# Output projection of the attention half: splitting w_out during heads 1 to 4 through a DRAM scratch, taking the last head's rows from SBUF, and starting the output tiles one step earlier

A Trainium2 kernel in raw Bass, reviewed for correctness before it was run.

## The reference

~~~python
import math
import jax, jax.numpy as jnp
from jax import lax
import numpy as np
D_MODEL = 1024
BATCH = 1
SEQ = 2048
DEPTH = 1
CHUNK = 64
Q_BLOCK = 128
N_MIXERS = 3
D_FF = 4 * D_MODEL
EPS = 1e-6
A_HEADS = 8
A_HEAD_DIM = D_MODEL // (2 * A_HEADS)
A_V_DIM = 2 * A_HEAD_DIM
POOL_WINDOWS = (2, 4, 8, 16)
POOL_GROUP = D_MODEL // len(POOL_WINDOWS)
C_HEADS = 8
C_HEAD_DIM = D_MODEL // C_HEADS
C_KV_HEADS = 2
IDX_HEADS = 8
IDX_DIM = 64
TOPK_MAX = 256
C_SPLIT_SIZES = (C_HEADS * C_HEAD_DIM, C_KV_HEADS * C_HEAD_DIM, C_KV_HEADS * C_HEAD_DIM,
                 IDX_HEADS * IDX_DIM, IDX_DIM, IDX_HEADS)
C_IN = sum(C_SPLIT_SIZES)
kernel_name = "hybrid_diffattn_pool_dsa_trunk"
def _n_layers_of(mixer):
    return len([i for i in range(DEPTH) if i % N_MIXERS == mixer])
def rms_norm(x, g):
    xf = x.astype(jnp.float32)
    y = xf * lax.rsqrt(jnp.mean(xf * xf, axis=-1, keepdims=True) + EPS)
    return (y * g.astype(jnp.float32)).astype(x.dtype)
def diff_attention(h, w_in, q_g, k_g, lq1, lk1, lq2, lk2, sub_g, w_out, lambda_init):
    B, S, _ = h.shape
    H, Dh = A_HEADS, A_HEAD_DIM
    q, k, v = jnp.split(h @ w_in, 3, axis=-1)
    q = rms_norm(q.reshape(B, S, H, 2, Dh), q_g)
    k = rms_norm(k.reshape(B, S, H, 2, Dh), k_g)
    v = v.reshape(B, S, H, A_V_DIM)
    f32 = jnp.float32
    lam = (jnp.exp(jnp.sum(lq1.astype(f32) * lk1.astype(f32)))
           - jnp.exp(jnp.sum(lq2.astype(f32) * lk2.astype(f32))) + lambda_init)
    nb = S // Q_BLOCK
    qb = q.reshape(B, nb, Q_BLOCK, H, 2, Dh).transpose(1, 0, 2, 3, 4, 5)
    key_chunk = jnp.arange(S) // CHUNK
    scale = Dh ** -0.5
    def block(args):
        qi, bi = args
        q_chunk = (bi * Q_BLOCK + jnp.arange(Q_BLOCK)) // CHUNK
        mask = key_chunk[None, :] <= q_chunk[:, None]
        s = jnp.einsum('bqhmd,bshmd->bhmqs', qi, k).astype(f32) * scale
        s = jnp.where(mask, s, -jnp.inf)
        p = jax.nn.softmax(s, axis=-1)
        pd = (p[:, :, 0] - lam * p[:, :, 1]).astype(v.dtype)
        return jnp.einsum('bhqs,bshe->bqhe', pd, v)
    o = lax.map(block, (qb, jnp.arange(nb)))
    o = o.transpose(1, 0, 2, 3, 4).reshape(B, S, H, A_V_DIM)
    o = rms_norm(o, sub_g) * (1.0 - lambda_init)
    return o.reshape(B, S, H * A_V_DIM) @ w_out
def pool_mixer(h, w_group, scale):
    B, S, D = h.shape
    hf = h.astype(jnp.float32)
    cs = jnp.pad(jnp.cumsum(hf, axis=1), ((0, 0), (1, 0), (0, 0)))
    t = jnp.arange(S)
    outs = []
    for g, w in enumerate(POOL_WINDOWS):
        c = cs[:, :, g * POOL_GROUP:(g + 1) * POOL_GROUP]
        prev = jnp.pad(c, ((0, 0), (w - 1, 0), (0, 0)))[:, :S]
        count = jnp.minimum(t + 1, w).astype(jnp.float32)
        mean = (c[:, 1:] - prev) / count[None, :, None]
        outs.append(mean - hf[:, :, g * POOL_GROUP:(g + 1) * POOL_GROUP])
    pooled = jnp.stack(outs, axis=2).astype(h.dtype)
    y = jnp.einsum('bsgc,gce->bsge', pooled, w_group).reshape(B, S, D)
    return y * scale
def dsa_attention(h, w_in, q_g, k_g, w_out):
    B, S, _ = h.shape
    H, G, Dh = C_HEADS, C_KV_HEADS, C_HEAD_DIM
    R = H // G
    f32 = jnp.float32
    offsets = list(np.cumsum(C_SPLIT_SIZES)[:-1])
    q, k, v, iq, ik, iw = jnp.split(h @ w_in, offsets, axis=-1)
    q = rms_norm(q.reshape(B, S, G, R, Dh), q_g)
    k = rms_norm(k.reshape(B, S, G, Dh), k_g)
    v = v.reshape(B, S, G, Dh)
    iq = iq.reshape(B, S, IDX_HEADS, IDX_DIM)
    iw = iw * (IDX_HEADS ** -0.5)
    topk = min(TOPK_MAX, S // 4)
    nb = S // Q_BLOCK
    qb = q.reshape(B, nb, Q_BLOCK, G, R, Dh).transpose(1, 0, 2, 3, 4, 5)
    iqb = iq.reshape(B, nb, Q_BLOCK, IDX_HEADS, IDX_DIM).transpose(1, 0, 2, 3, 4)
    iwb = iw.reshape(B, nb, Q_BLOCK, IDX_HEADS).transpose(1, 0, 2, 3)
    key_chunk = jnp.arange(S) // CHUNK
    def block(args):
        qi, iqi, iwi, bi = args
        q_chunk = (bi * Q_BLOCK + jnp.arange(Q_BLOCK)) // CHUNK
        admissible = key_chunk[None, :] <= q_chunk[:, None]
        logits = jnp.einsum('bqhd,bsd->bqhs', iqi, ik).astype(f32) * (IDX_DIM ** -0.5)
        score = jnp.einsum('bqh,bqhs->bqs', iwi.astype(f32), jax.nn.relu(logits))
        score = jnp.where(admissible[None], score, -jnp.inf)
        _, idx = lax.top_k(score, topk)
        valid = (idx // CHUNK) <= q_chunk[None, :, None]
        k_sel = jax.vmap(lambda kk, ii: kk[ii])(k, idx)
        v_sel = jax.vmap(lambda vv, ii: vv[ii])(v, idx)
        s = jnp.einsum('bqgrd,bqjgd->bqgrj', qi, k_sel).astype(f32) * (Dh ** -0.5)
        s = jnp.where(valid[:, :, None, None, :], s, -jnp.inf)
        p = jax.nn.softmax(s, axis=-1).astype(v.dtype)
        return jnp.einsum('bqgrj,bqjgd->bqgrd', p, v_sel)
    o = lax.map(block, (qb, iqb, iwb, jnp.arange(nb)))
    o = o.transpose(1, 0, 2, 3, 4, 5).reshape(B, S, H * Dh)
    return o @ w_out
def setup_inputs(seed: int = 0) -> dict:
    key = jax.random.key(seed)
    ks = jax.random.split(key, 24)
    f32 = jnp.float32
    nA, nB, nC = _n_layers_of(0), _n_layers_of(1), _n_layers_of(2)
    def w(k, shape, fan_in, gain=1.0):
        return jax.random.normal(k, shape, f32) * (gain * fan_in ** -0.5)
    def g(k, shape):
        return 1.0 + 0.02 * jax.random.normal(k, shape, f32)
    def lam(k, shape):
        return 0.1 * jax.random.normal(k, shape, f32)
    return {
        "x": jax.random.normal(ks[0], (BATCH, SEQ, D_MODEL), f32),
        "norm1_g": g(ks[1], (DEPTH, D_MODEL)),
        "norm2_g": g(ks[2], (DEPTH, D_MODEL)),
        "a_w_in": w(ks[3], (nA, D_MODEL, 3 * D_MODEL), D_MODEL),
        "a_q_norm_g": g(ks[4], (nA, A_HEAD_DIM)),
        "a_k_norm_g": g(ks[5], (nA, A_HEAD_DIM)),
        "a_lambda_q1": lam(ks[6], (nA, A_HEAD_DIM)),
        "a_lambda_k1": lam(ks[7], (nA, A_HEAD_DIM)),
        "a_lambda_q2": lam(ks[8], (nA, A_HEAD_DIM)),
        "a_lambda_k2": lam(ks[9], (nA, A_HEAD_DIM)),
        "a_subln_g": g(ks[10], (nA, A_V_DIM)),
        "a_w_out": w(ks[11], (nA, A_HEADS * A_V_DIM, D_MODEL), A_HEADS * A_V_DIM, 0.5),
        "b_w_group": w(ks[12], (nB, len(POOL_WINDOWS), POOL_GROUP, POOL_GROUP), POOL_GROUP),
        "b_scale": g(ks[13], (nB, D_MODEL)),
        "c_w_in": w(ks[14], (nC, D_MODEL, C_IN), D_MODEL),
        "c_q_norm_g": g(ks[15], (nC, C_HEAD_DIM)),
        "c_k_norm_g": g(ks[16], (nC, C_HEAD_DIM)),
        "c_w_out": w(ks[17], (nC, C_HEADS * C_HEAD_DIM, D_MODEL), C_HEADS * C_HEAD_DIM, 0.5),
        "mlp_w1": w(ks[18], (DEPTH, D_MODEL, D_FF), D_MODEL),
        "mlp_w2": w(ks[19], (DEPTH, D_FF, D_MODEL), D_FF, 0.5),
    }
def reference(x, norm1_g, norm2_g, a_w_in, a_q_norm_g, a_k_norm_g, a_lambda_q1, a_lambda_k1,
              a_lambda_q2, a_lambda_k2, a_subln_g, a_w_out, b_w_group, b_scale, c_w_in,
              c_q_norm_g, c_k_norm_g, c_w_out, mlp_w1, mlp_w2):
    h = x
    for i in range(DEPTH):
        m, j = i % N_MIXERS, i // N_MIXERS
        u = rms_norm(h, norm1_g[i])
        if m == 0:
            lambda_init = 0.8 - 0.6 * math.exp(-0.3 * i)
            y = diff_attention(u, a_w_in[j], a_q_norm_g[j], a_k_norm_g[j], a_lambda_q1[j],
                               a_lambda_k1[j], a_lambda_q2[j], a_lambda_k2[j], a_subln_g[j],
                               a_w_out[j], lambda_init)
        elif m == 1:
            y = pool_mixer(u, b_w_group[j], b_scale[j])
        else:
            y = dsa_attention(u, c_w_in[j], c_q_norm_g[j], c_k_norm_g[j], c_w_out[j])
        h = h + y
        u = rms_norm(h, norm2_g[i])
        h = h + jnp.square(jax.nn.relu(u @ mlp_w1[i])) @ mlp_w2[i]
    return h
_drawn_inputs = setup_inputs
def setup_inputs(seed=0):
    import zlib
    import numpy as np
    out = dict(_drawn_inputs(seed))
    spreads = {}
    factors = {'norm1_g': 3.651,
     'norm2_g': 4.854,
     'a_q_norm_g': 7.743,
     'a_k_norm_g': 6.673,
     'a_lambda_q1': 5.427,
     'a_lambda_k2': 8.0,
     'a_subln_g': 6.43}
    for name, (base, spread) in spreads.items():
        noise = np.random.default_rng([zlib.crc32(name.encode()), seed]).standard_normal(out[name].shape)
        drawn = base * np.exp(spread * noise) if base else spread * noise
        out[name] = __import__('jax').numpy.asarray(drawn.astype(out[name].dtype))
    for name, factor in factors.items():
        out[name] = (out[name] * factor).astype(out[name].dtype)
    return out
~~~

## The kernel before

This version passed the check below.

Parts that the change does not touch are left out, as marked.

~~~python
from contextlib import ExitStack
from dataclasses import dataclass
import concourse.bass as bass
from concourse import mybir
F32 = mybir.dt.float32
F32R = mybir.dt.float32r
BF16 = mybir.dt.bfloat16
ACT = mybir.ActivationFunctionType
ALU = mybir.AluOpType
AX = mybir.AxisListType
P = 128
S, D, DFF = 2048, 1024, 4096
H, DH = 8, 64
HD = 2 * DH
NT = S // P
KT = D // P
HALF = KT // 2
BANK = 512
TPB = BANK // P
EPS = 1e-6
SCALE = DH ** -0.5
LAMBDA_INIT = 0.2
MASKED = -1e30
US = 4
BIG = 8
OUT0 = 4
def banks_of(t):
    return t // TPB + 1
def bank_width(t, bank):
    return min(BANK, (t + 1) * P - bank * BANK)
def pieces_of(t, m):
    nb = banks_of(t)
    if nb == 1:
        return [(0, 1, 2 * m + t % 2)]
    if nb == 2:
# ... lines 36 to 39 left out
    return [(0, 2, 0), (2, 2, 2)]
def piece_keys(t, first, banks):
    return slice(first * BANK, min((first + banks) * BANK, (t + 1) * P))
def count_of(t):
# ... lines 44 to 49 left out
GROUPS = sum(banks_of(t) for t in range(NT))
PIECES = sum(count_of(t) for t in range(NT))
WIDE = sum(count_of(t) for t in range(NT) if count_of(t) > 1)
def split(a):
    return a // NT, a % NT
def group_count(a, n):
    h, t = split(a)
    return h * GROUPS + sum(banks_of(i) for i in range(t)) + n + 1
def groups_through(a):
    return group_count(a, banks_of(a % NT) - 1)
def piece_count(a, m, k):
# ... lines 61 to 79 left out
LAST_USERS = last_users()
def output_tile(h, j):
    return j - OUT0 if h == H - 1 else -2
def turn_order():
# ... lines 84 to 102 left out
TURNS = {what: i for i, what in enumerate(turn_order())}
TURN_LIST = list(TURNS)
CT = 8
CHUNKS = NT // CT
FT = 4
MADE = ("a11", "a12", "s3", "a22", "s2", "s4", "s1")
FACTORS = ("a11", "a12", "s2", "s1", "s3", "s4", "a22")
NP = len(FACTORS)
def made_with(t):
    return range(2) if t % 2 == 0 else range(2, NP)
def stage_places():
    used, order, places = {}, {}, {}
    for t in range(NT):
        if t < 3:
            group = (0, 1, 8, 9, 10)
        elif t < 7:
            group = (0, 1, 2, 3)
        elif t < NT - OUT0:
            group = (0, 1, 2, 3, 4, 5)
        elif t < NT - 2:
            group = (6, 7, 0, 1, 2, 3, 4, 5)
        elif t < NT - 1:
            group = (3, 5)
        else:
            group = (11, 12, 13, 14, 15)
        for o in made_with(t):
            place = group[order.get(group, 0) % len(group)]
            order[group] = order.get(group, 0) + 1
            places[t // 2, o] = place, used.get(place, 0)
            used[place] = used.get(place, 0) + 1
    return places, used
STAGE, STAGED = stage_places()
Y_STAGE = {11: (4, 0), 12: (6, 0), 13: (4, 1), 14: (6, 1), 15: (2, 1)}
Y_STAGED = {(0, 0): (), (0, 1): (15,), (1, 1): (13, 14), (1, 0): (11, 12)}
def staged_through(t, place):
    return sum(STAGE[i // 2, o][0] == place for i in range(t + 1) for o in made_with(i))
def attention_engines(nc, ctx, x, norm1_g, w_in, q_g, k_g, lambdas, w_out, sub_g, norm2_g, o_dram, u_dram,
                      h_dram, u_ops, at, banks, mlp):
    def sb(name, shape, dt=F32):
        return ctx.enter_context(nc.sbuf_tensor(name, shape, dt))
    def sem(name):
        return ctx.enter_context(nc.semaphore(name))
    u_ring = at("u_ring", [P, US, 2, KT, P], F32R, 0)
    q_hi = at("q_hi", [P, 2, S], F32R, 64)
    q_lo = at("q_lo", [P, 2, S], F32R, 80)
    k_s = [at("k_s0", [P, 2, S], F32R, 32), at("k_s1", [P, 2, S], F32R, 96)]
    v_s = [at("v_s0", [P, NT, 2 * HD], F32R, 48), at("v_s1", [P, NT, 2 * HD], F32R, 112)]
    p_all = at("p_all", [P, 3, S], F32, 128)
    p1 = p_all[:, 2, :]
    pt_hi = at("pt_hi", [P, 2, BANK], F32R, 152)
    pt_lo = at("pt_lo", [P, 2, BANK], F32R, 156)
    w_raw = at("w_raw", [P, 4, 2, 3, HD], F32, 160)
    w_hi = at("w_hi", [P, KT, 3 * HD], F32R, 172)
    w_lo = at("w_lo", [P, KT, 3 * HD], F32R, 184)
    w_out_hi = at("w_out_hi", [P, KT, D], F32R, 0)
    w_out_lo = at("w_out_lo", [P, KT, D], F32R, 32)
    w_out_raw = at("w_out_raw", [P, KT, D], F32, 32)
    g2_row = at("g2_row", [P, D], F32, 160)
    o_in = at("o_in", [P, D], F32, 164)
    u2_nat = at("u2_nat", [P, D], F32, 168)
    xh = at("xh", [P, 2, D], F32, 172)
    ot_hi = at("ot_hi", [P, 2, D], F32R, 180)
    ot_lo = at("ot_lo", [P, 2, D], F32R, 188)
    rows = mlp.rows
    qkv = rows[:, 0:6 * HD].rearrange("p (a c) -> p a c", a=2)
    qk_sq = rows[:, 6 * HD:6 * HD + 4 * (DH + 1)].rearrange("p (g d) -> p g d", g=4)
# ... lines 169 to 198 left out
    x_rs = sb("x_rs", [P, 2])
    g_o_raw = sb("g_o_raw", [P, 1])
    g_o = sb("g_o", [P, 1])
    h_ss = sb("h_ss", [P, 2])
    h_var = sb("h_var", [P, 2])
    h_rs = sb("h_rs", [P, 2])
    full = rows[:, 0:D].rearrange("p (n c) -> p n c", n=2)
    sum_row = qk_nat.rearrange("p g a d -> p (g a d)")
    p_stage = at("p_stage", [P, 3, S], F32R, 128)
    y_stage = at("y_stage", [P, CT, D], F32R, 0)
    def stage(pair, o):
        place = STAGE[pair, o][0]
        if place < 8:
            cols = slice(place // 2 * BANK, (place // 2 + 1) * BANK)
            return (q_hi, q_lo)[place % 2][:, :, cols]
        if place < 11:
            return p_stage[:, place - 8, 2 * BANK:4 * BANK].rearrange("p (k c) -> p k c", k=2)
        first, half = Y_STAGE[place]
        return y_stage[:, first:first + 2, half * BANK:(half + 1) * BANK]
    def staged(pair, o, part):
        return stage(pair, o)[:, :, part * 2 * P:(part + 1) * 2 * P]
    x_in = p_all[:, 0, :].rearrange("p (a d) -> p a d", a=2)
# ... lines 221 to 248 left out
    mask_set = sem("mask_set")
    z_summed, z_inverted, c_set = sem("z_summed"), sem("z_inverted"), sem("c_set")
    combined = sem("combined")
    p_turned, pt_hi_set, pt_lo_set, pv_done = (
        sem("p_turned"), sem("pt_hi_set"), sem("pt_lo_set"), sem("pv_done"))
    o_low_set, o_summed, o_squared, o_var_set, o_rs_set, o_normed = (
        sem("o_low_set"), sem("o_summed"), sem("o_squared"), sem("o_var_set"),
        sem("o_rs_set"), sem("o_normed"))
    o_stored = [sem("o_stored0"), sem("o_stored1")]
    w_out_loaded = [sem("w_out_loaded0"), sem("w_out_loaded1")]
    w_out_hi_set, w_out_lo_set = sem("w_out_hi_set"), sem("w_out_lo_set")
    g2_loaded = sem("g2_loaded")
    o_loaded, o_last_loaded, o_turned, ot_hi_set, ot_lo_set = (
        sem("o_loaded"), sem("o_last_loaded"), sem("o_turned"), sem("ot_hi_set"), sem("ot_lo_set"))
    xr_loaded = [sem("xr_loaded0"), sem("xr_loaded1")]
    multiplied, h_set, h_squared = sem("multiplied"), sem("h_set"), sem("h_squared")
    h_var_set, h_rs_set, u2_normed, u2_turned = (
        sem("h_var_set"), sem("h_rs_set"), sem("u2_normed"), sem("u2_turned"))
    u2_hi_set, u2_lo_set, u2_kept, u2_sum_set = (
        sem("u2_hi_set"), sem("u2_lo_set"), sem("u2_kept"), sem("u2_sum_set"))
# ... lines 269 to 271 left out
    ALL = H * NT
# ... lines 273 to 284 left out
    def act_split_weights(act, hp, pieces):
        for n in pieces:
            if hp:
                act.wait_ge(proj_half, 2 * hp * NT - (1 if n < 2 else 0))
            act.wait_ge(w_loaded[n], (hp + 1) * 48)
            act.activation(w_piece(w_hi, n), raw_piece(n), ACT.Copy).then_inc(w_hi_set, 1)
    def low_weights(engine, hp, n):
        engine.wait_ge(w_hi_set, hp * 4 + n + 1)
        engine.tensor_tensor(w_piece(w_lo, n), raw_piece(n), w_piece(w_hi, n).bitcast(F32), ALU.subtract)\
            .then_inc(w_lo_set[n], 1)
    def pe_project(pe, n, half, quarters=(0, 1)):
        hp, j = split(n)
        if quarters[0] == 0:
# ... lines 298 to 304 left out
            else:
                pe.wait_ge(u_loaded[n % US], 16 * ((n - NT) // US + 1))
        u = u_ring[:, n % US]
        for q in quarters:
# ... lines 309 to 313 left out
        if quarters[-1] == 1:
            last.then_inc(proj_half, 1)
    def act_keep_qkv(act, n):
        act.wait_ge(proj_half, 2 * n + 2)
        if n >= 2:
            act.wait_ge(qk_normed, n - 1)
            act.wait_ge(v_lo_set, n - 1)
        act.activation(qkv[:, n % 2, :], proj[:, 0:3 * HD], ACT.Copy).then_inc(qkv_kept, 1)
    def act_square_qk(act, n):
        act.wait_ge(qkv_kept, n + 1)
# ... lines 324 to 347 left out
    def act_v(act, n):
        hp, j = split(n)
        act.wait_ge(qkv_kept, n + 1)
        if hp >= 2:
            act.wait_ge(pv_done, (hp - 1) * GROUPS)
        act.activation(v_s[hp % 2][:, j, 0:HD], qkv[:, n % 2, 2 * HD:3 * HD], ACT.Copy).then_inc(v_hi_set, 1)
    def low_v(engine, n):
        hp, j = split(n)
        v = v_s[hp % 2]
        engine.wait_ge(v_hi_set, n + 1)
        engine.tensor_tensor(v[:, j, HD:2 * HD], qkv[:, n % 2, 2 * HD:3 * HD],
                             v[:, j, 0:HD].bitcast(F32), ALU.subtract).then_inc(v_lo_set, 1)
    def slot_of(*what):
        return TURNS[what] % 2
# ... lines 362 to 383 left out
    def pe_turn_qk(pe, n):
# ... lines 385 to 390 left out
        last.then_inc(qk_turned, 1)
    def turned(slot, g, rows=slice(0, P)):
        return turn[rows, slot, g * 2 * P:(g + 1) * 2 * P].rearrange("p (m r) -> p m r", m=2)
    def act_turned_qk(act, n):
# ... lines 395 to 397 left out
        if hp:
            act.wait_ge(scored, scores_through(n - NT))
        act.activation(q_hi[:, :, rows], turned(slot, 0), ACT.Copy, scale=g_q[:, :]).then_inc(q_hi_set, 1)
        act.activation(k_s[hp % 2][:, :, rows], turned(slot, 1), ACT.Copy).then_inc(k_hi_set, 1)
    def dve_turned_qk(dve, n):
        hp, j = split(n)
# ... lines 404 to 452 left out
    def act_exp(act, a, m, k):
        t, par = a % NT, a % 2
        if k == 0:
            act.wait_ge(bias_set, 2 * a + m + 1)
            if a == 0 and m == 0:
                act.wait_ge(u_normed, NT)
                act.wait_ge(u_turned, NT)
            if m == 0 and a >= 2:
                act.wait_ge(p_turned, groups_through(a - 2))
            if m == 1 and a:
                act.wait_ge(combined, a)
            for tile, plane, place in ((BIG, 0, 8), (BIG, 1, 10), (BIG + 1, 0, 9)):
                if a == ALL - NT + tile and m == plane:
                    act.wait_ge(u2_stored[place], 16 * STAGED[place])
        first, banks, place = pieces_of(t, m)[k]
        keys = piece_keys(t, first, banks)
        dst = (p_all[:, par, :] if m == 0 else p1)[:, keys]
        act.activation(dst, flat[:, place * BANK:place * BANK + keys.stop - keys.start], ACT.Exp,
                       bias=bias[:, par, m:m + 1],
                       accum_out=z_part[:, par, m, k:k + 1]).then_inc(exp_done, 1)
    def dve_combine(dve, a):
# ... lines 474 to 490 left out
        dve.scalar_tensor_tensor(p_all[:, par, cols], p1[:, cols], neg_c[:, par:par + 1],
                                 p_all[:, par, cols], ALU.mult, ALU.add).then_inc(combined, 1)
    def pe_turn_p(pe, a, n):
        if n == 0:
            pe.wait_ge(combined, a + 1)
        wait_slot(pe, "p", a, n)
        for c in range(bank_width(a % NT, n) // P):
            at = n * BANK + c * P
            last = pe.transpose(turn[:, slot_of("p", a, n), c * P:(c + 1) * P], p_all[:, a % 2, at:at + P],
                                ident[:, :])
        last.then_inc(p_turned, 1)
    def act_turned_p(act, a, n):
        g, width = group_count(a, n), bank_width(a % NT, n)
        act.wait_ge(p_turned, g)
        if g > 2:
            act.wait_ge(pv_done, g - 2)
        act.activation(pt_hi[:, g % 2, 0:width], turn[:, slot_of("p", a, n), 0:width], ACT.Copy)\
           .then_inc(pt_hi_set, 1)
    def dve_turned_p(dve, a, n):
        g, width = group_count(a, n), bank_width(a % NT, n)
        dve.wait_ge(pt_hi_set, g)
        dve.tensor_tensor(pt_lo[:, g % 2, 0:width], turn[:, slot_of("p", a, n), 0:width],
                          pt_hi[:, g % 2, 0:width].bitcast(F32), ALU.subtract).then_inc(pt_lo_set, 1)
    def pe_values(pe, a, n):
        h, t = split(a)
# ... lines 516 to 528 left out
    def act_output_low(act, a):
        par = a % 2
        act.wait_ge(pv_done, groups_through(a))
        act.wait_ge(z_inverted, a + 1)
        act.activation(o_tmp[:, par, :], o_acc[:, HD:2 * HD], ACT.Copy, scale=rz[:, par, 0:1])\
           .then_inc(o_low_set, 1)
    def dve_output(dve, a):
        par = a % 2
        dve.wait_ge(o_low_set, a + 1)
        if a >= 2:
            dve.wait_ge(o_stored[par], 16 * (a // 2))
        dve.scalar_tensor_tensor(o_sum[:, par, :], o_acc[:, 0:HD], rz[:, par, 0:1], o_tmp[:, par, :],
                                 ALU.mult, ALU.add).then_inc(o_summed, 1)
    def act_square_output(act, a):
        par = a % 2
        act.wait_ge(o_summed, a + 1)
        act.activation(o_tmp[:, par, :], o_sum[:, par, :], ACT.Square, scale=HD ** -0.5,
                       accum_out=o_ss[:, par:par + 1]).then_inc(o_squared, 1)
    def pool_output(pool, a):
# ... lines 548 to 559 left out
    def store_output(sp, a):
        h, t = split(a)
        sp.wait_ge(o_normed, a + 1)
        sp.dma_start(o_dram[t * P:(t + 1) * P, h * HD:(h + 1) * HD], o_sum[:, a % 2, :])\
          .then_inc(o_stored[a % 2], 16)
    def load_u(sp, n):
        sp.wait_ge(proj_half, 2 * (n - US) + 2)
        if n - NT < US:
            sp.wait_ge(u_stored[n % US], 16 * (NT // US))
        sp.dma_start(u_ring[:, n % US].rearrange("p a k r -> p (a k r)").bitcast(F32), u_dram[n % NT])\
          .then_inc(u_loaded[n % US], 16)
    def high_w_out(act, kt):
        if kt == 0:
            act.wait_ge(proj_half, 2 * ALL)
        act.wait_ge(w_out_loaded[kt // HALF], 16 * HALF)
        act.activation(w_out_hi[:, kt, :], w_out_raw[:, kt, :], ACT.Copy).then_inc(w_out_hi_set, 1)
    def low_w_out(engine, kt):
        engine.wait_ge(w_out_hi_set, kt + 1)
        engine.tensor_tensor(w_out_lo[:, kt, :], w_out_raw[:, kt, :], w_out_hi[:, kt, :].bitcast(F32),
                             ALU.subtract).then_inc(w_out_lo_set, 1)
    def o_row(t):
        return p_all[:, 0, 0:D] if t == NT - 1 else o_in
    def load_o(sp, t):
        if t == 0:
            for n in range(4):
                sp.wait_ge(w_lo_set[n], H)
            sp.wait_ge(proj_half, 2 * ALL)
            sp.dma_start(g2_row[:, :], norm2_g.to_broadcast([P, D])).then_inc(g2_loaded, 16)
        elif t < NT - 1:
            sp.wait_ge(o_turned, 2 * t)
        else:
            sp.wait_ge(p_turned, groups_through(ALL - 2))
        a = ALL - NT + t if t < NT - 2 else ALL - 2 * NT + t
        cols = slice(0, D if t < NT - 2 else D - HD)
        sp.wait_ge(o_stored[a % 2], 16 * (a // 2 + 1))
        sp.dma_start(o_row(t)[:, cols], o_dram[t * P:(t + 1) * P, cols])\
          .then_inc(o_last_loaded if t == NT - 1 else o_loaded, 16)
    def load_x(sp, t):
        if t >= 2:
            sp.wait_ge(h_stored[t % 2], 16 * (t // 2))
            sp.wait_ge(u2_normed, t - 1)
        sp.dma_start(xh[:, t % 2, :], x[t * P:(t + 1) * P, :]).then_inc(xr_loaded[t % 2], 16)
    def store_h(sp, t):
        sp.wait_ge(h_set, 2 * t + 2)
        sp.dma_start(h_dram[t * P:(t + 1) * P, :], xh[:, t % 2, :]).then_inc(h_stored[t % 2], 16)
    def store_u2(sp, t):
        pair = t // 2
# ... lines 607 to 610 left out
    def pe_turn_o(pe, t):
        if t == NT - 1:
            pe.wait_ge(o_last_loaded, 16)
        else:
            pe.wait_ge(o_loaded, 16 * (t + 1))
        for n in range(2):
            wait_slot(pe, "o", t, n)
            for c in range(HALF):
                kt = n * HALF + c
                rows = o_row(t)[:, kt * P:(kt + 1) * P]
                if t >= NT - 2 and kt == KT - 1:
                    pe.wait_ge(o_normed, ALL - NT + t + 1)
                    rows = o_sum[:, t % 2, :]
                last = pe.transpose(turn[:, slot_of("o", t, n), c * P:(c + 1) * P], rows, ident[:, :])
            last.then_inc(o_turned, 1)
    def act_turned_o(act, t):
        for n in range(2):
            act.wait_ge(o_turned, 2 * t + n + 1)
            if t >= 2:
                act.wait_ge(multiplied, 2 * (t - 1))
# ... lines 631 to 636 left out
            dve.scalar_tensor_tensor(ot_lo[:, t % 2, cols], turn[:, slot_of("o", t, n), :], g_o[:, :],
                                     ot_hi[:, t % 2, cols].bitcast(F32), ALU.mult, ALU.subtract)\
               .then_inc(ot_lo_set, 1)
    def product_bank(t, d):
        return proj if t <= NT - OUT0 else scores[:, 2 * (t % 2) + d, :]
    def pe_product(pe, t, d, parts=(0, 1)):
        if parts[0] == 0:
            if d == 0:
                pe.wait_ge(ot_lo_set, 2 * t + 2)
                pe.wait_ge(w_out_lo_set, KT)
            if t == 0 and d == 0:
                pe.wait_ge(qkv_kept, ALL)
            elif t <= NT - OUT0:
                pe.wait_ge(h_set, 2 * t + d)
            elif t <= NT - OUT0 + 2:
                pe.wait_ge(exp_done, scores_through(ALL - 1))
            else:
                pe.wait_ge(h_set, 2 * (t - 2) + d + 1)
        cols = slice(d * BANK, (d + 1) * BANK)
# ... lines 656 to 663 left out
    def dve_residual(dve, t, d):
        part = xh[:, t % 2, d * BANK:(d + 1) * BANK]
        dve.wait_ge(multiplied, 2 * t + d + 1)
        dve.wait_ge(xr_loaded[t % 2], 16 * (t // 2 + 1))
        dve.tensor_tensor(part, product_bank(t, d)[:, 0:BANK], part, ALU.add).then_inc(h_set, 1)
    def act_square_h(act, t):
        act.wait_ge(h_set, 2 * t + 2)
# ... lines 671 to 707 left out
    def act_factor(act, t, o):
# ... lines 709 to 724 left out
        elif place < 11:
            act.wait_ge(p_turned, groups_through(ALL - NT - 1))
            act.wait_ge(combined, ALL - NT)
        else:
            act.wait_ge(multiplied, 2 * NT)
        act.activation(staged(pair, o, 0), by_k(row), ACT.Copy).then_inc(u2_hi_set, 1)
    def act_keep_u2(act, t, n):
        pair = t // 2
# ... lines 733 to 738 left out
        act.wait_ge(u2_turned, 2 * t + n + 1)
        act.activation(full[:, n, :], u2_bank(t, n), ACT.Copy).then_inc(u2_kept, 1)
    def act_turned_u2(act, t):
        if t % 2 == 0:
# ... lines 743 to 745 left out
        else:
            act_factor(act, t, 2)
            act_factor(act, t, 3)
            act.wait_ge(u2_lo_set, NP * (t // 2) + 3)
            act.activation(sum_row, u2_bank(t, 0), ACT.Copy).then_inc(u2_kept, 1)
    def act_sums_u2(act, t):
        if t % 2:
# ... lines 753 to 762 left out
    def dve_turned_u2(dve, t):
# ... lines 764 to 771 left out
        if pair == 0:
            dve.wait_ge(qk_turned, ALL)
        dve.tensor_tensor(sum_row, full[:, 0, :], u2_bank(t, 0), ALU.subtract).then_inc(u2_sum_set, 1)
        dve.wait_ge(u2_turned, 2 * t + 2)
        dve.wait_ge(u2_sum_set, 4 * pair + 1)
        dve.tensor_tensor(full[:, 0, :], u2_bank(t, 1), sum_row, ALU.subtract).then_inc(u2_sum_set, 1)
        low_factor(dve, t, 2)
        low_factor(dve, t, 3)
        dve.wait_ge(u2_kept, 3 * pair + 3)
        dve.tensor_tensor(sum_row, u2_bank(t, 1), sum_row, ALU.add).then_inc(u2_sum_set, 1)
        dve.wait_ge(u2_sum_set, 4 * pair + 2)
        dve.tensor_tensor(full[:, 1, :], full[:, 1, :], full[:, 0, :], ALU.subtract).then_inc(u2_sum_set, 1)
    def dve_sums_u2(dve, t):
        if t % 2:
# ... lines 786 to 799 left out
    def sync(sp):
# ... lines 801 to 805 left out
        def store_u(j):
            sp.wait_ge(u_lo_set, j + 1)
            sp.dma_start(u_dram[j], u_ring[:, j % US].rearrange("p a k r -> p (a k r)").bitcast(F32))\
              .then_inc(u_stored[j % US], 16)
        for j in range(2, NT):
            sp.wait_ge(u_normed, j - 1)
# ... lines 812 to 819 left out
        store_u(NT - 1)
        for n in range(NT + 1, NT + 3):
            load_u(sp, n)
        for a in range(ALL):
            h, j = split(a)
            if a + NT + 3 < ALL:
                load_u(sp, a + NT + 3)
            if j == 4 and h + 2 < H:
                load_weights(sp, h + 2, range(4))
            if h == H - 1 and j < 2:
                if j == 0:
                    sp.wait_ge(scored, scores_through(a - 1))
                else:
                    sp.wait_ge(pv_done, groups_through(a - 2))
                for kt in range(j * HALF, (j + 1) * HALF):
                    sp.dma_start(w_out_raw[:, kt, :], w_out[kt * P:(kt + 1) * P, :])\
                      .then_inc(w_out_loaded[j], 16)
            t = output_tile(h, j)
            if t >= 1:
                store_h(sp, t - 1)
            if t >= -1:
                load_o(sp, t + 1)
            if t >= -1:
                load_x(sp, t + 1)
            if t >= 1:
                store_u2(sp, t - 1)
            if a >= 2:
                store_output(sp, a - 2)
        for t in range(NT - OUT0, NT):
            if t == NT - OUT0:
                load_o(sp, NT - 1)
            store_h(sp, t - 1)
            if t + 1 < NT - 1:
                load_o(sp, t + 1)
            if t + 1 < NT:
                load_x(sp, t + 1)
            if t == NT - 3:
                sp.wait_ge(pv_done, groups_through(ALL - 1))
                mlp.load_first_w1(sp)
            store_u2(sp, t - 1)
# ... lines 860 to 867 left out
                    sp.wait_ge(u2_stored[place], 16 * STAGED[place])
                for n in range(3, 5):
                    mlp.load_u(sp, 0, n)
        store_h(sp, NT - 1)
        for place in (1, 3, 5, 7):
            sp.wait_ge(u2_stored[place], 16 * STAGED[place])
        for n in range(5, NP):
            mlp.load_u(sp, 0, n)
        for par in range(2):
            sp.wait_ge(o_stored[par], 16 * (ALL // 2 - 1))
    def gpsimd(pool):
        pool.memset(ident[:, :], 0.0).then_inc(ident_set, 1)
        pool.wait_ge(ident_set, 1)
        pool.affine_select(out=ident[:, :], in_=ident[:, :], compare_op=ALU.not_equal, fill=1.0,
                           base=0, pattern=[[-1, P]], channel_multiplier=1).then_inc(ident_set, 1)
        pool.memset(minus_half[:, :], -0.5).then_inc(ident_set, 1)
        pool.memset(eps[:, :], EPS).then_inc(ident_set, 1)
        def x_factor(j):
            pool.wait_ge(x_squared, j + 1)
# ... lines 887 to 906 left out
        def small_step(a, n):
            h, j = split(a)
            if j == 0 and a:
                pool_output(pool, a - 2)
                pool_output(pool, a - 1)
            if n < ALL:
                pool_factor_qk(pool, n)
                pool_norm_qk(pool, n)
                low_v(pool, n)
            if j:
                pool_output(pool, a - 1)
            if h == H - 1 and j <= 3:
                low_w_out(pool, 2 * j)
                low_w_out(pool, 2 * j + 1)
            if output_tile(h, j) >= 0:
                pool_factor_h(pool, output_tile(h, j))
        def big_step(a, n):
            h, j = split(a)
            if j > BIG:
                pool_output(pool, a - 2)
            if j == NT - 1 and h + 2 < H:
                low_weights(pool, h + 2, 0)
                low_weights(pool, h + 2, 1)
# ... lines 930 to 947 left out
    def scalar(act):
# ... lines 949 to 956 left out
        def high_u(j):
            act.wait_ge(u_turned, j + 1)
            if j >= US:
                act.wait_ge(proj_half, 2 * (j - US) + 2)
                act.wait_ge(u_stored[j % US], 16 * (j // US))
            act.activation(u_ring[:, j % US, 0].rearrange("p k r -> p (k r)"),
                           flat[:, (j % 2) * D:(j % 2 + 1) * D], ACT.Copy).then_inc(u_hi_set, 1)
        load_weights(act, 0, (2, 3))
        x_square(0)
# ... lines 966 to 987 left out
        def first_step(a, n, nb):
# ... lines 989 to 995 left out
            act_norm_output(act, a - 2)
            act_output_low(act, a - 1)
            act_square_output(act, a - 1)
            if n < ALL:
                act_keep_qkv(act, n)
                act_square_qk(act, n)
                act_v(act, n)
            if n - 1 < ALL:
                act_turned_qk(act, n - 1)
            if n >= ALL:
                high_w_out(act, 0)
                high_w_out(act, 1)
        def small_step(a, n, nb):
            h, j = split(a)
            t = output_tile(h, j)
            act_exp(act, a, 0, 0)
            if a:
                act_turned_p(act, a - 1, 0)
            act_exp(act, a, 1, 0)
            for g in range(1, nb):
                act_turned_p(act, a - 1, g)
# ... lines 1017 to 1022 left out
            if n < ALL:
                act_keep_qkv(act, n)
                act_square_qk(act, n)
                act_v(act, n)
            if n - 1 < ALL:
                act_turned_qk(act, n - 1)
            if a:
                act_output_low(act, a - 1)
                act_square_output(act, a - 1)
            if h == H - 1 and 1 <= j <= 3:
                high_w_out(act, 2 * j)
                high_w_out(act, 2 * j + 1)
            if t >= -1:
                act_turned_o(act, t + 1)
            if t >= 0:
                act_square_h(act, t)
        def big_step(a, n, nb):
            h, j = split(a)
            t = output_tile(h, j)
            np = count_of(j)
            if j > BIG:
# ... lines 1044 to 1106 left out
    def vector(dve):
# ... lines 1108 to 1113 left out
        def low_u(j):
            dve.wait_ge(u_hi_set, j + 1)
            dve.tensor_tensor(u_ring[:, j % US, 1].rearrange("p k r -> p (k r)"),
                              flat[:, (j % 2) * D:(j % 2 + 1) * D],
                              u_ring[:, j % US, 0].rearrange("p k r -> p (k r)").bitcast(F32),
                              ALU.subtract).then_inc(u_lo_set, 1)
        def lambdas_and_gains():
            dve.wait_ge(consts_loaded, 16 * 9)
# ... lines 1122 to 1126 left out
            dve.wait_ge(lam_step, 2)
            dve.tensor_tensor(lam_d[:, :], lam_e[:, 1:2], lam_e[:, 0:1], ALU.subtract).then_inc(lam_step, 1)
            dve.wait_ge(lam_step, 3)
            dve.tensor_scalar(neg_lam[:, :], lam_d[:, :], LAMBDA_INIT, None, ALU.subtract)\
# ... lines 1131 to 1165 left out
            for g in range(1, nb):
                dve_turned_p(dve, a - 1, g)
            dve_combine(dve, a)
            dve_output(dve, a - 1)
            if n < ALL:
                dve_sum_qk(dve, n)
            if n - 1 < ALL:
                dve_turned_qk(dve, n - 1)
        def small_step(a, n, nb):
            t = output_tile(*split(a))
            dve_max(dve, a, 0, 0)
            dve_max(dve, a, 1, 0)
            for g in range(nb):
                dve_turned_p(dve, a - 1, g)
            if t >= 0:
                dve_residual(dve, t, 0)
            if t >= 1:
                dve_turned_u2(dve, t - 1)
            dve_combine(dve, a)
            if t >= 0:
                dve_residual(dve, t, 1)
            if t >= 1:
                dve_sums_u2(dve, t - 1)
            if n < ALL:
                dve_sum_qk(dve, n)
            if n - 1 < ALL:
                dve_turned_qk(dve, n - 1)
            if a:
                dve_output(dve, a - 1)
            if t >= -1:
                dve_turned_o(dve, t + 1)
            if t >= 0:
                dve_norm_u2(dve, t)
        def big_step(a, n, nb):
            h, j = split(a)
            t = output_tile(h, j)
            for k in range(2):
                dve_max(dve, a, 0, k)
            if j > BIG:
# ... lines 1205 to 1396 left out
Y_WEIGHTS = NP
WEIGHTS = 2 * NP
SLOTS = 5
NB = DFF // (FT * P)
ITS = CHUNKS * NB
STARTS = (True, True, False, True, False, False, False)
UP_BANKS = (6, 4, 6, 4, 6, 4, 6)
DOWN_BANKS = (0, 4, 0, 4, 0, 4, 0)
QUARTER_OF_Y = ((0, 0), (0, 0), (0, 1), (1, 1), (1, 1), (0, 1), (1, 0))
ADDED_BEFORE = tuple(max((i for i in range(p) if QUARTER_OF_Y[i] == QUARTER_OF_Y[p]), default=None)
                     for p in range(NP))
LAST_ADDED = {quarter: p for p, quarter in enumerate(QUARTER_OF_Y)}
# ... lines 1409 to 1412 left out
ADDS = 2 * NP
# ... lines 1414 to 1433 left out
class Mlp:
    def __init__(self, nc, ctx, at, u_ops, w1):
        def sem(name):
            return ctx.enter_context(nc.semaphore(name))
        self.rows = ctx.enter_context(nc.sbuf_tensor("rows", [P, 6 * HD + 4 * (DH + 1)], F32))
# ... lines 1439 to 1467 left out
def mlp_engines(nc, ctx, h_dram, w1, w2, out, at, banks, mlp, last_tile):
    def sem(name):
        return ctx.enter_context(nc.semaphore(name))
# ... lines 1471 to 1482 left out
    FULL_A = (a11, a12, s2[:, :, :], a21, a11, a12, a22)
# ... lines 1484 to 1650 left out
    def scalar(act):
# ... lines 1652 to 1683 left out
        def keep(it, p, place, func=ACT.Copy):
            wait_product(act, it, p)
            wait(act, a_lo_set, it * NP)
            act.activation(place, banks[:, UP_BANKS[p]:UP_BANKS[p] + 2, :], func).then_inc(kept_set, 1)
        def square(it, n, place):
            if n < C21:
# ... lines 1690 to 1694 left out
            act.activation(place, place, ACT.Square).then_inc(hid_set, 1)
        def body(b, it, chunk, first):
            if static(it, 0):
                high_w(it, 2)
# ... lines 1699 to 1741 left out
    def vector(dve):
# ... lines 1743 to 1750 left out
        def put_together(it, kept, p, place):
            dve.wait_ge(kept_set, it * 4 + kept)
            dve.wait_ge(u_used, it * 2 * NP + 2 * p + 2)
            dve.tensor_tensor(place, banks[:, UP_BANKS[p]:UP_BANKS[p] + 2, :], place, ALU.add).then_inc(summed_set, 1)
        def add(it, p, half):
            th, dh = QUARTER_OF_Y[p]
# ... lines 1757 to 1762 left out
            else:
                wait(dve, y_added, it * ADDS - ADDS + 2 * LAST_ADDED[th, dh] + half + 1)
            dve.tensor_tensor(part, banks[:, at:at + 2, :], part, ALU.add).then_inc(y_added, 1)
        def body(b, it, chunk, first):
            if static(it, 0):
                low_w1(it, 2)
# ... lines 1769 to 1791 left out
            dve.wait_ge(a_lo_set, it * NP + 1)
            dve.tensor_tensor(a11, a11, a21, ALU.subtract).then_inc(s_set, 1)
            dve.wait_ge(s_set, it * 4 + S3)
            dve.tensor_tensor(s2[:, :, :], a22, a11, ALU.subtract).then_inc(s_set, 1)
            low_a(it, 2)
            for p in range(NP):
# ... lines 1798 to 1805 left out
                if p == 0:
                    dve.tensor_tensor(a21, a21, a22, ALU.add).then_inc(s_set, 1)
                    dve.wait_ge(s_set, it * 4 + S2)
                    dve.wait_ge(a_lo_set, it * NP + 2)
                    dve.tensor_tensor(a12, a12, s2[:, :, :], ALU.subtract).then_inc(s_set, 1)
                if p >= 4 and not static(it, ITS - 1):
                    low_w1(it + 1, p - 4)
        blocks(dve, body)
    def tensor(pe):
        def up(it, p):
            pe.wait_ge(w1_lo_set, it * NP + p + 1)
            if p == 0 and static(it, 0):
                pe.wait_ge(last_tile.o_summed, H * NT)
                pe.wait_ge(last_tile.h_set, 2 * (NT - OUT0 + 1))
            elif p == 0:
                pe.wait_ge(y_added, it * ADDS - ADDS + 2 * 5 + 2)
# ... lines 1822 to 1841 left out
        def down(it, p):
# ... lines 1843 to 1853 left out
            for half in range(2):
# ... lines 1855 to 1863 left out
                last.then_inc(y_done, 1)
        def body(b, it, chunk, first):
            for p in range(NP):
                up(it, p)
                if p == 0 and static(it, 0):
                    last_tile.turn(pe)
            for p in range(NP):
                down(it, p)
        blocks(pe, body)
    return [sync, gpsimd, scalar, vector, tensor]
def build_program(nc, x, norm1_g, norm2_g, a_w_in, a_q_norm_g, a_k_norm_g, a_lambda_q1, a_lambda_k1,
                  a_lambda_q2, a_lambda_k2, a_subln_g, a_w_out, mlp_w1, mlp_w2, out):
    scratch = nc.dram_tensor("rows_scratch", [2, S, D], F32).ap()
    h_dram, o_dram = scratch[0], scratch[1]
    u_dram = nc.dram_tensor("u_scratch", [NT, P, 2 * D], F32).ap()
    u_ops = nc.dram_tensor("u_factors", [CHUNKS, NP, 2, P, TPB, 4 * P], F32).ap()
    PLACE = 196
    base = -(-nc.sbuf_base // 32) * 32
    with ExitStack() as ctx:
        ctx.enter_context(nc.sbuf_tensor("place", [P, PLACE * 256], F32))
        def at(name, shape, dt, kb):
            return nc.alloc_sbuf_tensor_at(name, shape, dt, offset=base + kb * 1024)
        banks = ctx.enter_context(nc.psum_tensor("banks", [P, 8, BANK], F32))
        mlp = Mlp(nc, ctx, at, u_ops, mlp_w1[0])
        attention, last_tile = attention_engines(
            nc, ctx, x[0], norm1_g, a_w_in[0], a_q_norm_g, a_k_norm_g,
            [a_lambda_q1, a_lambda_k1, a_lambda_q2, a_lambda_k2], a_w_out[0], a_subln_g, norm2_g, o_dram, u_dram,
            h_dram, u_ops, at, banks, mlp)
        mlp_parts = mlp_engines(nc, ctx, h_dram, mlp_w1[0], mlp_w2[0], out[0], at, banks, mlp, last_tile)
        with nc.Block() as block:
            @block.sync
            def _(sp):
                attention[0](sp)
                mlp_parts[0](sp)
            @block.gpsimd
            def _(pool):
                attention[1](pool)
# ... lines 1901 to 1913 left out
_INS = ["x", "norm1_g", "norm2_g", "a_w_in", "a_q_norm_g", "a_k_norm_g", "a_lambda_q1", "a_lambda_k1",
        "a_lambda_q2", "a_lambda_k2", "a_subln_g", "a_w_out", "mlp_w1", "mlp_w2"]
def kernel(**inputs):
# ... lines 1917 to 1921 left out
    for name in _INS:
        a = _np.ascontiguousarray(inputs[name])
        arrays[f"in_{name}"] = a
        args.append(nc.dram_tensor(f"in_{name}", a.shape, mybir.dt.from_np(a.dtype), kind="ExternalInput").ap())
    out = nc.dram_tensor("out", (1, S, D), F32, kind="ExternalOutput").ap()
# ... lines 1927 to 1930 left out
~~~

## The change

The high and low parts of `w_out` are no longer made in the last head. They are made one 128-row block at a time in heads 1 to 4, in the unused upper halves of the probability planes, stored to `w_out_parts` and loaded back when `u_ring`, `k_s0` and `v_s0` fall free. Every output tile now takes its first seven heads from `o_dram` and its last head straight from `o_sum`, so the last head stores nothing to DRAM. This allows `OUT0 = 3`: output tiles start one step sooner and the tail after the attention loop is one tile shorter.

~~~diff
--- before.py
+++ after.py
@@ -22,9 +22,10 @@
 LAMBDA_INIT = 0.2
 MASKED = -1e30
 US = 4
 BIG = 8
-OUT0 = 4
+OUT0 = 3
+W_OUT_HEADS = (1, 2, 3, 4)
 def banks_of(t):
     return t // TPB + 1
 def bank_width(t, bank):
     return min(BANK, (t + 1) * P - bank * BANK)
@@ -114,11 +115,11 @@
     used, order, places = {}, {}, {}
     for t in range(NT):
         if t < 3:
             group = (0, 1, 8, 9, 10)
-        elif t < 7:
+        elif t < 8:
             group = (0, 1, 2, 3)
-        elif t < NT - OUT0:
+        elif t < 12:
             group = (0, 1, 2, 3, 4, 5)
         elif t < NT - 2:
             group = (6, 7, 0, 1, 2, 3, 4, 5)
         elif t < NT - 1:
@@ -135,10 +136,12 @@
 Y_STAGE = {11: (4, 0), 12: (6, 0), 13: (4, 1), 14: (6, 1), 15: (2, 1)}
 Y_STAGED = {(0, 0): (), (0, 1): (15,), (1, 1): (13, 14), (1, 0): (11, 12)}
 def staged_through(t, place):
     return sum(STAGE[i // 2, o][0] == place for i in range(t + 1) for o in made_with(i))
+def split_w_out(h, j, first):
+    return 2 * (h - W_OUT_HEADS[0]) + (j - first) // 3 if h in W_OUT_HEADS and j in (first, first + 3) else None
 def attention_engines(nc, ctx, x, norm1_g, w_in, q_g, k_g, lambdas, w_out, sub_g, norm2_g, o_dram, u_dram,
-                      h_dram, u_ops, at, banks, mlp):
+                      h_dram, u_ops, w_out_parts, at, banks, mlp):
     def sb(name, shape, dt=F32):
         return ctx.enter_context(nc.sbuf_tensor(name, shape, dt))
     def sem(name):
         return ctx.enter_context(nc.semaphore(name))
@@ -155,9 +158,8 @@
     w_hi = at("w_hi", [P, KT, 3 * HD], F32R, 172)
     w_lo = at("w_lo", [P, KT, 3 * HD], F32R, 184)
     w_out_hi = at("w_out_hi", [P, KT, D], F32R, 0)
     w_out_lo = at("w_out_lo", [P, KT, D], F32R, 32)
-    w_out_raw = at("w_out_raw", [P, KT, D], F32, 32)
     g2_row = at("g2_row", [P, D], F32, 160)
     o_in = at("o_in", [P, D], F32, 164)
     u2_nat = at("u2_nat", [P, D], F32, 168)
     xh = at("xh", [P, 2, D], F32, 172)
@@ -204,8 +206,10 @@
     h_rs = sb("h_rs", [P, 2])
     full = rows[:, 0:D].rearrange("p (n c) -> p n c", n=2)
     sum_row = qk_nat.rearrange("p g a d -> p (g a d)")
     p_stage = at("p_stage", [P, 3, S], F32R, 128)
+    w_out_raw = p_all[:, 0, D:2 * D]
+    w_out_split = p_stage[:, 1:3, D:2 * D]
     y_stage = at("y_stage", [P, CT, D], F32R, 0)
     def stage(pair, o):
         place = STAGE[pair, o][0]
         if place < 8:
@@ -254,10 +258,10 @@
     o_low_set, o_summed, o_squared, o_var_set, o_rs_set, o_normed = (
         sem("o_low_set"), sem("o_summed"), sem("o_squared"), sem("o_var_set"),
         sem("o_rs_set"), sem("o_normed"))
     o_stored = [sem("o_stored0"), sem("o_stored1")]
-    w_out_loaded = [sem("w_out_loaded0"), sem("w_out_loaded1")]
-    w_out_hi_set, w_out_lo_set = sem("w_out_hi_set"), sem("w_out_lo_set")
+    w_out_raw_loaded, w_out_hi_set, w_out_lo_set = sem("w_out_raw_loaded"), sem("w_out_hi_set"), sem("w_out_lo_set")
+    w_out_stored, w_out_loaded = sem("w_out_stored"), sem("w_out_loaded")
     g2_loaded = sem("g2_loaded")
     o_loaded, o_last_loaded, o_turned, ot_hi_set, ot_lo_set = (
         sem("o_loaded"), sem("o_last_loaded"), sem("o_turned"), sem("ot_hi_set"), sem("ot_lo_set"))
     xr_loaded = [sem("xr_loaded0"), sem("xr_loaded1")]
@@ -460,8 +464,10 @@
             if m == 0 and a >= 2:
                 act.wait_ge(p_turned, groups_through(a - 2))
             if m == 1 and a:
                 act.wait_ge(combined, a)
+            if m == 0 and t == BIG and a // NT in W_OUT_HEADS:
+                act.wait_ge(w_out_stored, 64 * (a // NT - W_OUT_HEADS[0] + 1))
             for tile, plane, place in ((BIG, 0, 8), (BIG, 1, 10), (BIG + 1, 0, 9)):
                 if a == ALL - NT + tile and m == plane:
                     act.wait_ge(u2_stored[place], 16 * STAGED[place])
         first, banks, place = pieces_of(t, m)[k]
@@ -534,9 +540,11 @@
            .then_inc(o_low_set, 1)
     def dve_output(dve, a):
         par = a % 2
         dve.wait_ge(o_low_set, a + 1)
-        if a >= 2:
+        if a >= ALL - NT + 2:
+            dve.wait_ge(o_turned, 2 * ((a - 2) % NT) + 2)
+        elif a >= 2:
             dve.wait_ge(o_stored[par], 16 * (a // 2))
         dve.scalar_tensor_tensor(o_sum[:, par, :], o_acc[:, 0:HD], rz[:, par, 0:1], o_tmp[:, par, :],
                                  ALU.mult, ALU.add).then_inc(o_summed, 1)
     def act_square_output(act, a):
@@ -567,17 +575,28 @@
         if n - NT < US:
             sp.wait_ge(u_stored[n % US], 16 * (NT // US))
         sp.dma_start(u_ring[:, n % US].rearrange("p a k r -> p (a k r)").bitcast(F32), u_dram[n % NT])\
           .then_inc(u_loaded[n % US], 16)
+    def load_raw_w_out(sp, kt):
+        if kt:
+            sp.wait_ge(w_out_lo_set, kt)
+        sp.dma_start(w_out_raw, w_out[kt * P:(kt + 1) * P, :]).then_inc(w_out_raw_loaded, 16)
     def high_w_out(act, kt):
-        if kt == 0:
-            act.wait_ge(proj_half, 2 * ALL)
-        act.wait_ge(w_out_loaded[kt // HALF], 16 * HALF)
-        act.activation(w_out_hi[:, kt, :], w_out_raw[:, kt, :], ACT.Copy).then_inc(w_out_hi_set, 1)
+        act.wait_ge(w_out_raw_loaded, 16 * (kt + 1))
+        if kt:
+            act.wait_ge(w_out_stored, 32 * kt)
+        act.activation(w_out_split[:, 0, :], w_out_raw, ACT.Copy).then_inc(w_out_hi_set, 1)
     def low_w_out(engine, kt):
         engine.wait_ge(w_out_hi_set, kt + 1)
-        engine.tensor_tensor(w_out_lo[:, kt, :], w_out_raw[:, kt, :], w_out_hi[:, kt, :].bitcast(F32),
-                             ALU.subtract).then_inc(w_out_lo_set, 1)
+        engine.tensor_tensor(w_out_split[:, 1, :], w_out_raw, w_out_split[:, 0, :].bitcast(F32), ALU.subtract)\
+            .then_inc(w_out_lo_set, 1)
+    def store_w_out(sp, kt):
+        sp.wait_ge(w_out_lo_set, kt + 1)
+        for part in range(2):
+            sp.dma_start(w_out_parts[part, kt], w_out_split[:, part, :].bitcast(F32)).then_inc(w_out_stored, 16)
+    def load_w_out(sp, part, kt):
+        w = (w_out_hi, w_out_lo)[part]
+        sp.dma_start(w[:, kt, :].bitcast(F32), w_out_parts[part, kt]).then_inc(w_out_loaded, 16)
     def o_row(t):
         return p_all[:, 0, 0:D] if t == NT - 1 else o_in
     def load_o(sp, t):
         if t == 0:
@@ -588,10 +607,10 @@
         elif t < NT - 1:
             sp.wait_ge(o_turned, 2 * t)
         else:
             sp.wait_ge(p_turned, groups_through(ALL - 2))
-        a = ALL - NT + t if t < NT - 2 else ALL - 2 * NT + t
-        cols = slice(0, D if t < NT - 2 else D - HD)
+        a = ALL - 2 * NT + t
+        cols = slice(0, D - HD)
         sp.wait_ge(o_stored[a % 2], 16 * (a // 2 + 1))
         sp.dma_start(o_row(t)[:, cols], o_dram[t * P:(t + 1) * P, cols])\
           .then_inc(o_last_loaded if t == NT - 1 else o_loaded, 16)
     def load_x(sp, t):
@@ -617,9 +636,9 @@
             wait_slot(pe, "o", t, n)
             for c in range(HALF):
                 kt = n * HALF + c
                 rows = o_row(t)[:, kt * P:(kt + 1) * P]
-                if t >= NT - 2 and kt == KT - 1:
+                if kt == KT - 1:
                     pe.wait_ge(o_normed, ALL - NT + t + 1)
                     rows = o_sum[:, t % 2, :]
                 last = pe.transpose(turn[:, slot_of("o", t, n), c * P:(c + 1) * P], rows, ident[:, :])
             last.then_inc(o_turned, 1)
@@ -642,9 +661,10 @@
     def pe_product(pe, t, d, parts=(0, 1)):
         if parts[0] == 0:
             if d == 0:
                 pe.wait_ge(ot_lo_set, 2 * t + 2)
-                pe.wait_ge(w_out_lo_set, KT)
+                if t == 0:
+                    pe.wait_ge(w_out_loaded, 16 * 2 * KT)
             if t == 0 and d == 0:
                 pe.wait_ge(qkv_kept, ALL)
             elif t <= NT - OUT0:
                 pe.wait_ge(h_set, 2 * t + d)
@@ -825,26 +845,42 @@
             if a + NT + 3 < ALL:
                 load_u(sp, a + NT + 3)
             if j == 4 and h + 2 < H:
                 load_weights(sp, h + 2, range(4))
+            kt = split_w_out(h, j, 1)
+            if kt is not None:
+                if j == 1:
+                    sp.wait_ge(p_turned, groups_through(a - 2))
+                load_raw_w_out(sp, kt)
+            kt = split_w_out(h, j, 3)
+            if kt is not None:
+                store_w_out(sp, kt)
+            place = a - (ALL - NT - US + 1)
+            if 0 <= place < US:
+                if place == 0:
+                    sp.wait_ge(w_out_stored, 32 * KT)
+                sp.wait_ge(proj_half, 2 * (ALL - US + place + 1))
+                for kt in (2 * place, 2 * place + 1):
+                    load_w_out(sp, 0, kt)
             if h == H - 1 and j < 2:
                 if j == 0:
                     sp.wait_ge(scored, scores_through(a - 1))
                 else:
                     sp.wait_ge(pv_done, groups_through(a - 2))
                 for kt in range(j * HALF, (j + 1) * HALF):
-                    sp.dma_start(w_out_raw[:, kt, :], w_out[kt * P:(kt + 1) * P, :])\
-                      .then_inc(w_out_loaded[j], 16)
+                    load_w_out(sp, 1, kt)
             t = output_tile(h, j)
             if t >= 1:
                 store_h(sp, t - 1)
-            if t >= -1:
+            if h == H - 1 and j == 1:
+                load_o(sp, 0)
+                load_x(sp, 0)
+            if t >= 0:
                 load_o(sp, t + 1)
-            if t >= -1:
                 load_x(sp, t + 1)
             if t >= 1:
                 store_u2(sp, t - 1)
-            if a >= 2:
+            if 2 <= a < ALL - NT + 2:
                 store_output(sp, a - 2)
         for t in range(NT - OUT0, NT):
             if t == NT - OUT0:
                 load_o(sp, NT - 1)
@@ -873,9 +909,9 @@
             sp.wait_ge(u2_stored[place], 16 * STAGED[place])
         for n in range(5, NP):
             mlp.load_u(sp, 0, n)
         for par in range(2):
-            sp.wait_ge(o_stored[par], 16 * (ALL // 2 - 1))
+            sp.wait_ge(o_stored[par], 16 * (ALL - NT) // 2)
     def gpsimd(pool):
         pool.memset(ident[:, :], 0.0).then_inc(ident_set, 1)
         pool.wait_ge(ident_set, 1)
         pool.affine_select(out=ident[:, :], in_=ident[:, :], compare_op=ALU.not_equal, fill=1.0,
@@ -914,11 +950,8 @@
                 pool_norm_qk(pool, n)
                 low_v(pool, n)
             if j:
                 pool_output(pool, a - 1)
-            if h == H - 1 and j <= 3:
-                low_w_out(pool, 2 * j)
-                low_w_out(pool, 2 * j + 1)
             if output_tile(h, j) >= 0:
                 pool_factor_h(pool, output_tile(h, j))
         def big_step(a, n):
             h, j = split(a)
@@ -1001,11 +1034,8 @@
                 act_square_qk(act, n)
                 act_v(act, n)
             if n - 1 < ALL:
                 act_turned_qk(act, n - 1)
-            if n >= ALL:
-                high_w_out(act, 0)
-                high_w_out(act, 1)
         def small_step(a, n, nb):
             h, j = split(a)
             t = output_tile(h, j)
             act_exp(act, a, 0, 0)
@@ -1028,11 +1058,11 @@
                 act_turned_qk(act, n - 1)
             if a:
                 act_output_low(act, a - 1)
                 act_square_output(act, a - 1)
-            if h == H - 1 and 1 <= j <= 3:
-                high_w_out(act, 2 * j)
-                high_w_out(act, 2 * j + 1)
+            kt = split_w_out(h, j, 2)
+            if kt is not None:
+                high_w_out(act, kt)
             if t >= -1:
                 act_turned_o(act, t + 1)
             if t >= 0:
                 act_square_h(act, t)
@@ -1171,9 +1201,10 @@
                 dve_sum_qk(dve, n)
             if n - 1 < ALL:
                 dve_turned_qk(dve, n - 1)
         def small_step(a, n, nb):
-            t = output_tile(*split(a))
+            h, j = split(a)
+            t = output_tile(h, j)
             dve_max(dve, a, 0, 0)
             dve_max(dve, a, 1, 0)
             for g in range(nb):
                 dve_turned_p(dve, a - 1, g)
@@ -1191,8 +1222,11 @@
             if n - 1 < ALL:
                 dve_turned_qk(dve, n - 1)
             if a:
                 dve_output(dve, a - 1)
+            kt = split_w_out(h, j, 2)
+            if kt is not None:
+                low_w_out(dve, kt)
             if t >= -1:
                 dve_turned_o(dve, t + 1)
             if t >= 0:
                 dve_norm_u2(dve, t)
@@ -1874,8 +1908,9 @@
 def build_program(nc, x, norm1_g, norm2_g, a_w_in, a_q_norm_g, a_k_norm_g, a_lambda_q1, a_lambda_k1,
                   a_lambda_q2, a_lambda_k2, a_subln_g, a_w_out, mlp_w1, mlp_w2, out):
     scratch = nc.dram_tensor("rows_scratch", [2, S, D], F32).ap()
     h_dram, o_dram = scratch[0], scratch[1]
+    w_out_parts = nc.dram_tensor("w_out_parts", [2, KT, P, D], F32).ap()
     u_dram = nc.dram_tensor("u_scratch", [NT, P, 2 * D], F32).ap()
     u_ops = nc.dram_tensor("u_factors", [CHUNKS, NP, 2, P, TPB, 4 * P], F32).ap()
     PLACE = 196
     base = -(-nc.sbuf_base // 32) * 32
@@ -1887,9 +1922,9 @@
         mlp = Mlp(nc, ctx, at, u_ops, mlp_w1[0])
         attention, last_tile = attention_engines(
             nc, ctx, x[0], norm1_g, a_w_in[0], a_q_norm_g, a_k_norm_g,
             [a_lambda_q1, a_lambda_k1, a_lambda_q2, a_lambda_k2], a_w_out[0], a_subln_g, norm2_g, o_dram, u_dram,
-            h_dram, u_ops, at, banks, mlp)
+            h_dram, u_ops, w_out_parts, at, banks, mlp)
         mlp_parts = mlp_engines(nc, ctx, h_dram, mlp_w1[0], mlp_w2[0], out[0], at, banks, mlp, last_tile)
         with nc.Block() as block:
             @block.sync
             def _(sp):
~~~

## The check

The check is the build for the chip, then a run in the instruction-level simulator with its race detector on. The run must end, and the outputs must be finite and agree with the reference within bounds. The ways it can end:

A. it passes
B. a data race: two accesses to the same memory (SBUF, PSUM or DRAM) that nothing orders, a PSUM bank conflict among them
C. a semaphore race: a wait that different increments can meet, or an increment or clear that is not ordered with a wait and can change what the wait sees
D. deadlock or hang: instructions wait on each other for ever, whether the build finds the cycle, the simulator stops, or the run times out
E. NaN or inf turns up in an output or on the way
F. wrong values: finite, but they differ from the reference by more than the check allows
G. a read of memory that was never written or still holds another tile's data, or an access out of bounds
H. the build refuses the kernel: no space, an operand or instruction that the hardware rules do not allow, or a check of the builder such as low-precision accumulation
I. the chip stops the program with an error

## The review, before the run

**Staging planes, heads 1 to 4.** `w_out_raw` is the upper half of plane 0; `w_out_split` is the upper halves of planes 1 and 2. Tiles 0 to 7 touch keys below 1024 only, so the last earlier users are tiles 14 and 15 of the previous head. At `j == 1` SP waits `p_turned, groups_through(a - 2)`, and a-2 is tile 15. That covers PE's reads of planes 0 and 1, and through `combined` DVE's read of plane 2. Tile 8's exp waits `w_out_stored` at 64·h, exactly two blocks × two parts × 16 per head. Planes 1 and 2 are written later on the same in-order engine. Safe.

**Block chain.** `split_w_out` gives kt = 0..7 over heads 1..4, with load at j=1,4, split at j=2,5 and store at j=3,6. Raw kt waits `w_out_lo_set` ≥ kt. High kt waits `w_out_raw_loaded` 16(kt+1) and `w_out_stored` 32·kt. Low follows high, and the store follows low. Only one block is in flight on each semaphore, so no DMA wait can be met by a later block's increments. SP's waits point to an earlier step, so no cycle appears.

**Loading back.** `place = a - 109` runs 0..3 for a = 109..112. A `u_ring` slot is 8 KiB, two kt blocks. Slot `place` was last read for n = 124+place; the wait 2·(124+place+1) covers both halves. The last `load_u` is at a=108. Before the first read from DRAM, SP waits `w_out_stored` 256, the full total. The low part goes over `k_s0` after head 6 is scored and over `v_s0` after its `pv_done`. PE waits 16·2·8 = 256 on `w_out_loaded`, which is 16 DMAs.

**`o_sum` and `o_dram`.** Stores now end at a=111, so each `o_stored` ends at 56·16 = 896, which the final wait asks for. `load_o` asks at most 16·56. `dve_output` for a=112 and 113 waits for stores 110 and 111. From a=114 it waits `o_turned` 2t+2 of the tile that held that half, and `store_output` stops at the same place. At that point DVE has already passed `dve_turned_o` of that tile. Column block 7 comes from `o_sum[:, t % 2, :]` after `o_normed`; the parity agrees because 112 is even.

**Earlier `load_o(0)` and `load_x(0)` at j=1.** They overwrite `w_raw` and `w_hi`; the waits on `w_lo_set` and `proj_half, 2 * ALL` are inside `load_o(0)`, before both DMAs.

**Stage places.** Tile t's factors now come at step t+4. Tile 3 falls at step 7, where tiles 4 to 7 have been scored, so places 2 and 3 are free. Tile 8 falls at step 12, after tile 11. Tile 12 falls in the tail. Its five factors make tile 3 reuse place 0 within the tile. SP's step-7 work before `store_u2(3)` depends only on earlier steps, so the store can run. Places 0 to 3 are all reused by tile 9, which orders the early `u_ops` stores before later loads.

**PSUM.** Tiles up to 13 use `proj`; 14 and 15 use banks 0,1 and 2,3 of `scores`, each first used after the last exp. The MLP's first product in banks 6 and 7 waits `h_set` 28, tile 13's residual.

**Build and numerics.** Shapes agree, the `F32R` to `F32` DMA views follow `load_u`, and the split arithmetic is unchanged. One more semaphore is used.

**Least trusted place.** In big steps PE turns o tile j-2, and Pool starts `pool_output(pool, a - 2)` for that same tile in that same step. The old code needed this only for tiles 14 and 15. If ScalarE's big step applied the norm after evacuating a turn that PE issues behind `pe_turn_o`, the engines would lock. The visible order, Pool's output first under `j > BIG` and a matching opening condition on ScalarE, suggests the norm comes early. The first tail iteration has the same shape with tile 14. The omitted lines leave this partly open.

Chances: A 66%, B 10%, C 3%, D 13%, E 1%, F 3%, G 1%, H 2%, I 1%.

Forecast: A

## The result

The version passed the check. It also gave the right result on a Trainium2 chip.

## Which parts matter

Each of these was run through the same check:

- the change without its part at lines 829 to 846 (from `if h == H - 1 and j < 2:`) of the kernel before: was refused by the build ("IndexError: too many indices for AP: access pattern is 2-dimensional, but 3 were indexed /   line 1946, in kernel: build_program(nc, *args, out) /   line 1913, in build_program: @block.sync")

## Why

The check passed and the chip gave the right result. The reasons below are read from the code; the slips named are not run.

**Staging halves of the probability planes.** The blocks of `w_out` pass through columns `D:2 * D` of the three planes. Tiles 0 to 7 use keys below 1024, so these columns are idle from the end of tile 15 of one head to tile 8 of the next.
- At `j == 1` SP waits `p_turned, groups_through(a - 2)`, and `a - 2` is that tile 15. PE turns follow `combined`, so DVE's reads of plane 2 are covered too.
- Before tile 8's first exp, ScalarE waits `64 * (a // NT - W_OUT_HEADS[0] + 1)`. Two blocks a head, two stores a block and 16 a store make exactly 64 per head.
- A wait of 32 per head would not itself cover every store of the head's two blocks.

**One block at a time.** `split_w_out` gives loads at j = 1 and 4, splits at 2 and 5, stores at 3 and 6. `load_raw_w_out` waits `w_out_lo_set, kt`. `high_w_out` waits for the raw block and `w_out_stored, 32 * kt`. No later block's DMA can meet an earlier block's wait.

**Load back over live buffers.**
- `place` runs 0 to 3 for a = 109 to 112. A slot of `u_ring` is 8 KiB, two blocks of `w_out_hi`. Slot `place` was last read for n = 124 + place, and `proj_half` is awaited to 2·(125 + place).
- The last `load_u` is issued at a = 108.
- The low parts go over `k_s0` after `scored` and over `v_s0` after `pv_done`, both through head 6.
- PE waits `16 * 2 * KT` = 256, the sum of sixteen loads. A smaller count could pass with a block still missing.

**`o_sum` as PE's source.** The stores cover outputs 0 to 111, so each `o_stored` ends at 56·16 = 896. That is the most any wait asks: `dve_output` for a = 112 and 113, `load_o` for tiles 14 and 15, and the final wait. Ending the stores two steps sooner would leave 880, and those waits would never be met.

From a = 114 the half is freed by `o_turned, 2 * ((a - 2) % NT) + 2`. In a small step `dve_output(a - 1)` comes before `dve_turned_o` of tile j - 2, so it needs tile j - 3, turned one step earlier. Had the wait named the tile of `a` itself, DVE would stop at `dve_output(a)`. PE's `pe_turn_o` for that tile waits `o_normed`, which depends on that same output, so neither could move.

**Column block 7.** `load_o` now brings only `D - HD` columns. `pe_turn_o` takes block 7 from `o_sum` for every tile. Keeping its old `t >= NT - 2` would have read columns of `o_in` that `load_o` no longer fills.

**The shift of one step.** Tiles up to 13 use `proj`; 14 and 15 take banks 0, 1 and 2, 3 of `scores` after the last exp. The second stage bound moved from 7 to 8 and the third stays at 12, the value `NT - OUT0` had before, so the groups keep pace with the scored columns of q.

**Evidence.** The run without the part at lines 829 to 846 was refused because `w_out_raw` is now 2-D while the old SP code indexes it with three indices. It shows that this part cannot be left out, and nothing about ordering. Where ScalarE's big step normalises an output relative to PE's turn of it lies in left-out lines; that the runs ended is the direct evidence there.

## On a chip

A chip run was made here and gave the right result. A simulator pass alone would leave open real DMA timing: the Trainium skill page "DMA: Bandwidth & Descriptors" says partial counts of a shared semaphore do not tell which bytes have landed, and the code shares `w_out_stored` and `w_out_loaded` among DMAs in flight but waits only for full sums. One good run does not show every timing.

## The review in hindsight

The forecast was right. The steps that decided it were counts: tile 15 behind `groups_through(a - 2)`, 64 per head on `w_out_stored`, 896 on `o_stored`, and `dve_turned_o` of the needed tile lying earlier in DVE's order than `dve_output`.

The stage places were worded less well. "Places 0 to 3 are all reused by tile 9" holds if it means by the time of tile 9, but not of tile 9 alone. The group of six starts at tile 8, which takes places 0 and 1; tile 9 takes 2, 3, 4, 5 and 0. Tiles 8 and 9 together cover 0 to 3. The sentence "Its five factors make tile 3 reuse place 0 within the tile" follows one about tile 12, which makes two factors; tile 3 is the one with five. That reuse was already there before the change. Neither wording altered the forecast.

Naming the norm of the last head in the big steps as the least trusted place was fair, since its ScalarE order is in left-out lines.

## What to carry to other kernels

When scratch data borrows part of a buffer, find every engine's last access before it and the first access after it, and check that a wait covers each. When a consumer moves from a DRAM copy to the on-chip tile, replace every wait on the dropped stores and recount the final total. Check also that the new wait names work that every engine reaches earlier in its own order. When a tensor changes shape, its old users must change with it: here the build refused the one left behind.
